# A change to a kernel

A Trainium2 kernel in raw Bass. Each change is traced through the code before it is run; then its result is given, and at the end why.

## The inputs

From the reference program:

~~~python
D_MODEL = 2048
BATCH = 1
SEQ = 256
DEPTH = 2
Q_BLOCK = 128
ROPE_THETA = 500000.0
ROPE_FRACTION_DENOM = 4
NORM_EPS = 1e-6
A_HEADS = 4
A_QK_DIM = 64
A_V_DIM = 128
B_HEADS = 4
B_HEAD_DIM = 128
IDX_HEADS = 8
IDX_DIM = 64
IDX_TOPK_MAX = 256
C_HEADS = 8
C_NOPE_DIM = 128
C_ROPE_DIM = 64
C_QK_DIM = C_NOPE_DIM + C_ROPE_DIM
C_V_DIM = 128
C_KV_RANK = 512
N_BRANCHES = 3
A_OUT = A_HEADS * A_V_DIM
B_OUT = B_HEADS * B_HEAD_DIM
C_OUT = C_HEADS * C_V_DIM
MIX_WIDTH = A_OUT + B_OUT + C_OUT
IN_WIDTHS = (
    A_HEADS * 2 * A_QK_DIM,
    A_HEADS * 2 * A_QK_DIM,
    A_OUT,
    B_HEADS * B_HEAD_DIM,
    B_HEAD_DIM,
    B_HEAD_DIM,
    IDX_HEADS * IDX_DIM,
    IDX_DIM,
    IDX_HEADS,
    C_HEADS * C_QK_DIM,
    C_KV_RANK,
    C_ROPE_DIM,
    N_BRANCHES * D_MODEL,
)
IN_WIDTH = sum(IN_WIDTHS)
D_FF = ((8 * D_MODEL + 3 * 256 - 1) // (3 * 256)) * 256
kernel_name = 'hybrid_gated_diff_dsa_mla_block'
_drawn_inputs = setup_inputs
def setup_inputs(seed: int = 0) -> dict:
    key = jax.random.key(seed)
    ks = jax.random.split(key, 20)
    def nrm(k, shape, scale):
        return jax.random.normal(k, shape, jnp.float32) * scale
    def gain(k, n):
        return 1.0 + 0.02 * jax.random.normal(k, (DEPTH, n), jnp.float32)
    return {
        'x': nrm(ks[0], (BATCH, SEQ, D_MODEL), 1.0),
        'attn_norm': gain(ks[1], D_MODEL),
        'w_in': nrm(ks[2], (DEPTH, D_MODEL, IN_WIDTH), D_MODEL ** -0.5),
        'a_q_norm': gain(ks[3], A_QK_DIM),
        'a_k_norm': gain(ks[4], A_QK_DIM),
        'a_lambda': nrm(ks[5], (DEPTH, 4, A_QK_DIM), 0.1),
        'a_sub_norm': gain(ks[6], A_V_DIM),
        'b_q_norm': gain(ks[7], B_HEAD_DIM),
        'b_k_norm': gain(ks[8], B_HEAD_DIM),
        'idx_k_norm': gain(ks[9], IDX_DIM),
        'c_q_norm': gain(ks[10], C_QK_DIM),
        'c_kv_norm': gain(ks[11], C_KV_RANK),
        'w_kv_b': nrm(ks[12], (DEPTH, C_KV_RANK, C_HEADS * (C_NOPE_DIM + C_V_DIM)), C_KV_RANK ** -0.5),
        'c_k_norm': gain(ks[13], C_QK_DIM),
        'w_branch': nrm(ks[14], (DEPTH, MIX_WIDTH, D_MODEL), MIX_WIDTH ** -0.5),
        'w_out': nrm(ks[15], (DEPTH, D_MODEL, D_MODEL), D_MODEL ** -0.5),
        'ffn_norm': gain(ks[16], D_MODEL),
        'w_gate_up': nrm(ks[17], (DEPTH, D_MODEL, 2 * D_FF), D_MODEL ** -0.5),
        'w_down': nrm(ks[18], (DEPTH, D_FF, D_MODEL), D_FF ** -0.5),
    }
def setup_inputs(seed=0):
    import zlib
    import numpy as np
    out = dict(_drawn_inputs(seed))
    spreads = {}
    factors = {'attn_norm': 3.419,
     'a_q_norm': 8.0,
     'a_k_norm': 8.0,
     'a_sub_norm': 7.711,
     'b_q_norm': 8.0,
     'b_k_norm': 8.0,
     'idx_k_norm': 6.831,
     'c_q_norm': 8.0,
     'c_kv_norm': 8.0,
     'c_k_norm': 8.0,
     'ffn_norm': 2.701}
    for name, (base, spread) in spreads.items():
        noise = np.random.default_rng([zlib.crc32(name.encode()), seed]).standard_normal(out[name].shape)
        drawn = base * np.exp(spread * noise) if base else spread * noise
        out[name] = __import__('jax').numpy.asarray(drawn.astype(out[name].dtype))
    for name, factor in factors.items():
        out[name] = (out[name] * factor).astype(out[name].dtype)
    return out
~~~

## The kernel

This version passes the check below. Parts that the changes do not touch are left out, as marked.

~~~python
import math
from contextlib import ExitStack, contextmanager
import numpy as np
import concourse.bass as bass
from concourse import mybir
from concourse.alu_op_type import AluOpType as ALU
F32 = mybir.dt.float32
F32R = mybir.dt.float32r
ACT = mybir.ActivationFunctionType
AX = mybir.AxisListType.X
ds = bass.ds
P = 128
SEQ, D, DEPTH = 256, 2048, 2
NT = SEQ // P
KT = D // P
A_HEADS, A_QK, A_V = 4, 64, 128
B_HEADS, B_DIM = 4, 128
I_HEADS, I_DIM = 8, 64
C_HEADS, C_NOPE, C_ROPE, C_V, C_RANK = 8, 128, 64, 128, 512
# ... lines 20 to 26 left out
AQ, AK, AV, BQ, BK, BV, IQ, IK, IW, CQ, CKV, CKR, GATES = [sum(W_COLS[:n]) for n in range(len(W_COLS) + 1)]
N = 512
KU = 2
RING = 4
UB = 8
PC = GATES // 10
PROJ1, PROJ2 = 6, 4
NG = 3 * D // N
NC = D // N
NF = D_FF // N
B_A = PROJ1 + PROJ2
B_KV = B_A + A_HEADS
B_C = B_KV + 1
B_BR = B_C + C_HEADS
B_OUT = B_BR + NC
# ... lines 42 to 46 left out
V_OUT, V_FF, V_DN, DVE_GROUPS = 3 * NC, 4 * NC, 4 * NC + 2 * NF, 5 * NC + 2 * NF
# ... lines 48 to 67 left out
class Steps:
    def __init__(self, eng, sem, mark):
        self.eng, self.sem, self.mark, self.base, self.n = eng, sem, mark, 0, 0
    def hold(self):
        self.eng.sem_inc(self.mark, 1)
    def __call__(self, ins, wait=True):
        self.n += 1
        ins.then_inc(self.sem, 1)
        if wait:
            self.eng.wait_ge(self.sem, self.base + self.n)
    @contextmanager
    def turn(self, i, count, stride):
# ... lines 80 to 83 left out
        self.eng.sem_inc(self.sem, stride - self.n)
        self.base, self.n = base, n + count * stride
def hybrid_trunk(nc, x, attn_norm, w_in, a_q_norm, a_k_norm, a_lambda, a_sub_norm, b_q_norm, b_k_norm,
# ... lines 87 to 90 left out
    gate_store = nc.dram_tensor("gate_store", (DEPTH * NG, P, NT * N), F32, kind="Internal").ap()
    with ExitStack() as ctx:
        def sb(name, shape, dt=F32):
            return ctx.enter_context(nc.sbuf_tensor(name, shape, dt))
        def sem(name):
            return ctx.enter_context(nc.semaphore(name))
        acc = ctx.enter_context(nc.psum_tensor("acc", [P, 8, 512], F32))
        xs = sb("xs", [P, NT, D])
        opa = [sb("opa_hi", [P, KT, SEQ], F32R), sb("opa_lo", [P, KT, SEQ], F32R)]
        opb = [sb("opb_hi", [P, KT, SEQ], F32R), sb("opb_lo", [P, KT, SEQ], F32R)]
        raw = sb("w_raw", [P, RING, KU, N])
        w_hi = sb("w_hi", [P, RING, KU, N], F32R)
        w_lo = sb("w_lo", [P, RING, KU, N], F32R)
        arena = sb("arena", [P, NT * (GATES + C_HEADS * (C_NOPE + C_V))])
        nat = sb("nat", [P, NT, N])
# ... lines 106 to 114 left out
        stats = sb("stats", [P, 48])
# ... lines 116 to 118 left out
        root_sb = sb("root_sb", [P, 48])
        lam = sb("lam", [P, 8])
        laminit = sb("laminit", [P, DEPTH, 2])
        iws = sb("iws", [P, NT, I_HEADS])
        top8 = sb("top8", [P, NT, 8])
        nmax = sb("nmax", [P, 2, NT])
        sums = sb("sums", [P, 2, NT])
        rsum = sb("rsum", [P, 2, NT])
        krot = sb("krot", [P, NT, C_ROPE])
        rck = sb("rck", [P, NT, C_HEADS])
# ... lines 129 to 135 stand in the diff
            return small[:, a:a + n]
        q_rows = part(0, NT * C_QK).rearrange("p (t n) -> p t n", t=NT)
        k_rows = part(384, NT * C_QK).rearrange("p (t n) -> p t n", t=NT)
        v_rows = part(768, NT * C_V).rearrange("p (t n) -> p t n", t=NT)
        qk_rows = part(0, 2 * NT * P).rearrange("p (m t n) -> p m t n", m=2, t=NT)
        bq_rows = part(1024, NT * P).rearrange("p (t n) -> p t n", t=NT)
        ik_rows = part(768, NT * P).rearrange("p (t n) -> p t n", t=NT)
# ... lines 143 to 149 left out
        t_row = part(0, NT * N).rearrange("p (t n) -> p t n", t=NT)
        sg = part(1024, NT * N).rearrange("p (t n) -> p t n", t=NT)
        gg = part(2048, NT * N).rearrange("p (t n) -> p t n", t=NT)
        raw_landed = [sem(f"raw_landed{s}") for s in range(RING)]
        hi_ready, lo_ready, unit_done = sem("hi_ready"), sem("lo_ready"), sem("unit_done")
        act_emptied, dve_emptied = sem("act_emptied"), sem("dve_emptied")
        const_landed, gains_landed, stored = sem("const_landed"), sem("gains_landed"), sem("stored")
        x_landed = [sem(f"x_landed{j}") for j in range(NC)]
        rope_landed, x_now = sem("rope_landed"), sem("x_now")
        pool_const, gcol_t, gains_free = sem("pool_const"), sem("gcol_t"), sem("gains_free")
        dve_step, dve_mark = sem("dve_step"), sem("dve_mark")
        var_ready, root_ready = sem("var_ready"), sem("root_ready")
        rx_ready, rs_ready = sem("rx_ready"), sem("rs_ready")
        gnow_ready = sem("gnow_ready")
        x_t, x_hi, x_lo = sem("x_t"), sem("x_hi"), sem("x_lo")
        m_rows, m_t, m_hi, m_lo = sem("m_rows"), sem("m_t"), sem("m_hi"), sem("m_lo")
        ckv_t, ckv_hi, ckv_lo = sem("ckv_t"), sem("ckv_hi"), sem("ckv_lo")
        ao_rows, ao_t, ao_hi, ao_lo = sem("ao_rows"), sem("ao_t"), sem("ao_hi"), sem("ao_lo")
        i_staged, i_t, i_sb, i_scored, i_relu, i_summed = (sem("i_staged"), sem("i_t"), sem("i_sb"),
                                                           sem("i_scored"), sem("i_relu"), sem("i_summed"))
        lam_dots, lam_exp = sem("lam_dots"), sem("lam_exp")
# ... lines 171 to 177 stand in the diff
            return l * (BLOCKS * UB) + blk * UB
        def bank(pair, t=None, n=N):
            return acc[:, 2 * pair:2 * pair + 2, 0:n] if t is None else acc[:, 2 * pair + t, 0:n]
        @block.sync
        def _(sp):
            def weights(w, k_units):
                return w.rearrange("l (u k p) n -> p (l u) k n", k=KU, p=P), k_units
            win, wkv, wbr, wout, wgu, wdn = (weights(w_in, UB), weights(w_kv_b, 2), weights(w_branch, UB),
                                             weights(w_out, UB), weights(w_gate_up, UB), weights(w_down, 2 * NF))
            def unit(n, m, w, l, u, col, width=N):
# ... lines 188 to 190 left out
                sp.dma_start(raw[:, slot:slot + 1, :, 0:width],
                             view[:, ds(l * per + u, 1), :, ds(col, width)]).then_inc(raw_landed[slot], 16)
# ... lines 193 to 198 left out
            for j in range(NC):
                sp.dma_start(xs[:, :, j * N:(j + 1) * N], x_rows[:, :, j * N:(j + 1) * N]).then_inc(x_landed[j], 16)
            with sp.Fori(0, DEPTH) as l:
                with sp.Fori(0, PROJ1) as c:
                    n = sp.snap(units(l, 0) + c * UB)
                    for m in range(UB):
                        unit(n, m, win, l, m, c * PC, PC)
                with sp.Fori(0, PROJ2) as c:
                    n = sp.snap(units(l, PROJ1) + c * UB)
                    for m in range(UB):
                        unit(n, m, win, l, m, (PROJ1 + PROJ2 - 1) * PC - c * PC, PC)
                with sp.Fori(0, A_HEADS) as c:
                    n = sp.snap(units(l, B_A) + c * UB)
                    for m in range(UB):
                        unit(n, m, win, l, m, GATES + c * N)
                for m in range(UB):
                    unit(units(l, B_KV), m, wkv, l, m % 2, (m // 2) * N)
                with sp.Fori(0, C_HEADS) as c:
                    n = sp.snap(units(l, B_C) + c * UB)
                    for m in range(UB):
                        unit(n, m, win, l, m, GATES + A_HEADS * N + c * N)
                with sp.Fori(0, NC) as c:
                    n = sp.snap(units(l, B_BR) + c * UB)
                    for m, u in enumerate((2, 3, 0, 1, 4, 5, 6, 7)):
                        unit(n, m, wbr, l, u, c * N)
                with sp.Fori(0, NC) as c:
                    n = sp.snap(units(l, B_OUT) + c * UB)
                    for m in range(UB):
                        unit(n, m, wout, l, m, c * N)
                with sp.Fori(0, NF) as c:
                    n = sp.snap(units(l, B_FF) + c * (2 * UB))
                    for m in range(2 * UB):
                        unit(n, m, wgu, l, m % UB, c * N + (m // UB) * D_FF)
                with sp.Fori(0, NF) as c:
# ... lines 233 to 235 left out
            sp.wait_ge(dve_emptied, CREDIT + DEPTH * DVE_GROUPS)
# ... lines 237 to 239 left out
        def _(pool):
            pool.memset(ident[:, :], 0.0).then_inc(pool_const, 1)
            pool.memset(causal[:, :], 0.0).then_inc(pool_const, 1)
            pool.memset(raw[:, :, :, PC:N], 0.0).then_inc(pool_const, 1)
# ... lines 244 to 258 left out
        def _(pe):
# ... lines 260 to 301 left out
            with pe.Fori(0, DEPTH) as l:
                for j in range(NC):
# ... lines 304 to 306 left out
                    rows_to_cols(2 * j, xs[:, :, j * N:(j + 1) * N]).then_inc(x_t, 1)
# ... lines 308 to 336 left out
                pe.wait_ge(act_emptied, l * ACT_GROUPS + (2 + PROJ1 + 2))
                rows_to_cols(4, proj[:, :, CKV:CKV + C_RANK]).then_inc(ckv_t, 1)
                A = head["a"]
                with pe.Fori(0, A_HEADS // 2) as i:
# ... lines 341 to 343 left out
                    for e in range(2):
# ... lines 345 to 362 left out
                        def a_out():
                            pe.wait_ge(A["p_sb"], h + (e + 1))
                            pe.wait_ge(A["o_out"], h + (e + 1))
# ... lines 366 to 376 left out
                B, C = head["b"], head["c"]
                pe.wait_ge(A["o_out"], (l + 1) * A_HEADS + 1)
                with pe.Fori(0, C_HEADS // 2) as i:
# ... lines 380 to 383 left out
                    for e in range(2):
                        pe.wait_ge(act_emptied, g + (e + 1))
                        def c_t():
                            pe.wait_ge(C["staged"], h + (e + 1))
# ... lines 388 to 395 left out
                            mm.then_inc(C["qk_t"], 1)
                        def c_scores():
                            pe.wait_ge(C["qk_sb"], h + (e + 1))
# ... lines 399 to 401 left out
                        def c_p_t():
                            pe.wait_ge(C["p_ready"], h + (e + 1))
                            probs_t(4, e_sb[:, 0], C["p_t"])
                        def c_out():
                            pe.wait_ge(C["p_sb"], h + (e + 1))
                            pe.wait_ge(C["o_out"], h + (e + 1))
# ... lines 408 to 423 left out
                        if e == 0:
                            pe.wait_ge(B["o_out"], hb + 1)
                        whole(n, e * UB, opa, e, after)
                def branches(n, j, after):
                    for r, (pair, k0, us) in enumerate(((0, 4, (0, 1)), (1, 0, (2, 3)), (3, 8, (4, 5, 6, 7)))):
                        pe.wait_ge(dve_emptied, l * DVE_GROUPS + j * 3 + (r + 1))
                        if after is first_chunk:
                            if r == 0:
                                pe.wait_ge(act_emptied, l * ACT_GROUPS + (ACT_GROUPS - 1 + 2))
                                pe.wait_ge(B["o_out"], (l + 1) * B_HEADS + 1)
# ... lines 434 to 436 left out
                            if r == 2:
                                pe.wait_ge(C["o_out"], (l + 1) * C_HEADS + 1)
# ... lines 439 to 442 left out
                def ao_cols():
                    pe.wait_ge(ao_rows, l + 1)
                    rows_to_cols(4, proj[:, :, 0:A_HEADS * A_V]).then_inc(ao_t, 1)
# ... lines 446 to 454 left out
                def x_cols(j):
                    pe.wait_ge(dve_emptied, l * DVE_GROUPS + (CREDIT + V_OUT + j + 1))
                    pe.wait_ge(x_lo, l * (2 * NC) + (NC + j))
                    rows_to_cols(4, xs[:, :, j * N:(j + 1) * N]).then_inc(x_t, 1)
                for j in range(NC):
                    pe.wait_ge(dve_emptied, l * DVE_GROUPS + (CREDIT + (V_OUT - 3 + j if j < 2 else V_OUT + j - 2) + 1))
# ... lines 461 to 474 left out
                def hidden_t(j):
                    pe.wait_ge(dve_emptied, l * DVE_GROUPS + (j * 2 + (CREDIT + V_FF + 2)))
# ... lines 477 to 483 left out
                for e in range(2):
                    pe.wait_ge(dve_emptied, l * DVE_GROUPS + (CREDIT + V_FF + e - 1))
                    whole(units(l, B_FF), e * UB, opb, e, {1: lambda: x_cols(NC - 1)} if e == 0 else {}, N,
                          need_ff if e == 0 else None)
                with pe.Fori(1, NF) as j:
                    n = pe.snap(units(l, B_FF) + j * (2 * UB))
                    for e in range(2):
                        pe.wait_ge(dve_emptied, l * DVE_GROUPS + j * 2 + (CREDIT + V_FF + e - 1))
# ... lines 492 to 495 left out
                def down(n, m0, kk, value, first, last, after={}):
                    pe.wait_ge(jit_lo, value)
                    for c in range(NC):
                        if first and c < 2:
                            pe.wait_ge(dve_emptied, l * DVE_GROUPS + (CREDIT + V_DN + c - 1))
                        if first and c == 2:
                            pe.wait_ge(h_sb, l * NF + (NF + 1))
                        for u in range(2):
                            unit(n, m0 + 2 * c + u, opa, 4 * (kk % 2) + KU * u, c, first and u == 0, last and u == 1)
                            if 2 * c + u in after:
                                after[2 * c + u]()
                down(units(l, B_DN), 0, 0, l * NF + 1, True, False, {1: lambda: hidden_t(NF - 1)})
                with pe.Fori(0, (NF - 3) // 2) as i:
                    n = pe.snap(units(l, B_DN + 1) + i * (2 * UB))
                    for e in range(2):
                        down(n, e * UB, 1 + e, l * NF + i * 2 + (e + 2), False, False)
                for e in range(2):
                    down(units(l, BLOCKS - 2 + e), 0, 1 + e, l * NF + (NF - 1 + e), False, e == 1)
        @block.scalar
        def _(act):
# ... lines 516 to 522 left out
            def through(n, nq, m0, after, units_=UB):
                for m in range(UB):
                    if m < units_:
                        hi(n, nq, m0 + m + RING)
                    if m in after:
                        after[m](n)
            def bases(l, blk, i=None, per=1):
                n, q = units(l, blk), l * (BLOCKS * UB * 4) + blk * UB * 4
                if i is None:
                    return n, q
                return act.snap(n + i * (per * UB)), act.snap(q + i * (per * UB * 4))
            def done(n, m):
                act.wait_ge(unit_done, n + (RING + m + 1))
            def root(value, v, r):
                act.wait_ge(var_ready, value)
                act.activation(r, v, ACT.Sqrt).then_inc(root_ready, 1)
            def split_hi(value, t_sem, dst, b0, gain, h_sem):
                act.wait_ge(t_sem, value)
                src = acc[:, b0:b0 + 2, :].rearrange("p b (k s) -> p (b k) s", s=SEQ)
                if gain is None:
                    copy(dst, src).then_inc(h_sem, 1)
                    return
                for k in range(4):
                    ins = copy(dst[:, k], src[:, k], gain[:, k:k + 1])
                ins.then_inc(h_sem, 1)
            def load_gains(l):
                at = 0
                for name, width in GAINS:
                    act.dma_start(gains[:, at:at + width],
                                  gain_of[name][ds(l, 1), :].to_broadcast([P, width])).then_inc(gains_landed, 16)
                    at += width
                act.dma_start(lamb, a_lambda.rearrange("l f d -> l (f d)")[ds(l, 1), :].to_broadcast([P, 4 * A_QK])
                              .rearrange("p (f d) -> p f d", f=4)).then_inc(gains_landed, 16)
            act.dma_start(rope_sb[:, :, :], rope_tab.rearrange("(t p) n -> p t n", p=P)).then_inc(rope_landed, 16)
            act.sem_inc(act_emptied, 2)
            act.wait_ge(pool_const, 6)
# ... lines 559 to 566 stand in the diff
                act.wait_ge(gnow_ready, l + 1)
                for j in range(NC):
                    split_hi(l * (2 * NC) + (j + 1), x_t, opa[0][:, 4 * j:4 * j + 4], 2 * j,
# ... lines 570 to 583 stand in the diff
                root(l * 4 + 2, stats[:, 0:44], root_sb[:, 0:44])
                with act.Fori(0, PROJ2 // 2) as i:
                    n, nq = bases(l, PROJ1, i, 2)
                    h = act.snap(l * PROJ2 + i * 2)
                    for e in range(2):
                        def pair_sb(n):
                            act.wait_ge(i_t, h + (e + 1))
                            copy(q_t, acc[:, 4, :])
# ... lines 592 to 596 left out
                        def leave(n):
                            leave_proj(n, e * UB + 7, e, (PROJ1 + PROJ2 - 1) * PC - e * PC - i * (2 * PC))
                        through(n, nq, e * UB, {4: pair_sb, 6: pair_relu, 7: leave})
                split_hi(l + 1, ckv_t, opb[0][:, 0:4], 4, gnow[:, 2 * KT:2 * KT + 4], ckv_hi)
                act.wait_ge(lam_dots, l + 1)
                act.activation(lam[:, 2:4], lam[:, 0:2], ACT.Exp).then_inc(lam_exp, 1)
                def save_gate(n, m, e, value, chunk, saved):
                    done(n, m)
                    act.wait_ge(gate_saved, saved)
# ... lines 606 to 608 left out
                    act.wait_ge(act_emptied, value)
                    act.dma_start(gate_store[ds(chunk, 1)].rearrange("a p n -> p (a n)"),
                                  nat.rearrange("p t n -> p (t n)")).then_inc(gate_saved, 16)
                def exps(S, value, maps):
                    act.wait_ge(S["maxed"], value)
# ... lines 614 to 618 left out
                A, B, C = head["a"], head["b"], head["c"]
                with act.Fori(0, A_HEADS // 2) as i:
                    n, nq = bases(l, B_A, i, 2)
                    h = act.snap(l * A_HEADS + i * 2)
                    for e in range(2):
# ... lines 624 to 629 left out
                        def a_o(n):
                            act.wait_ge(A["o_done"], h + (e + 1))
                            copy(proj[:, :, ds(AQ + i * (2 * A_V) + e * A_V, A_V)],
                                 acc[:, 7, 0:SEQ].rearrange("p (t n) -> p t n", t=NT)).then_inc(A["o_out"], 1)
                        def leave(n):
                            save_gate(n, e * UB + 7, e, l * ACT_GROUPS + i * 2 + (2 + G_A + e + 1),
                                      l * NG + i * 2 + e, l * (NG * 16) + i * 32 + (16 * e + 16))
# ... lines 637 to 639 left out
                        through(n, nq, e * UB, {1: a_qk_sb, 3: lambda n: exps(A, h + (e + 1), (0, 1)),
                                                5: a_p_sb, 7: a_o_leave})
                n, nq = bases(l, B_KV)
                def leave_kv(m):
                    j = m // 2
                    done(n, m)
                    copy(kv_rows[:, :, j * N:(j + 1) * N], bank(j % 2)).then_inc(act_emptied, 1)
                through(n, nq, 0, {m: (lambda n, m=m: leave_kv(m)) for m in (1, 3, 5, 7)})
                root(l * 4 + 3, stats[:, 0:42], root_sb[:, 0:42])
                with act.Fori(0, C_HEADS // 2) as i:
                    n, nq = bases(l, B_C, i, 2)
                    h = act.snap(l * C_HEADS + i * 2)
                    hb = act.snap(l * B_HEADS + i)
                    for e in range(2):
                        def c_qk_sb(n):
                            act.wait_ge(C["qk_t"], h + (e + 1))
                            half = C_QK // 2
                            copy(q_t[0:half, :], acc[0:half, 4, :])
                            copy(k_t[0:half, :], acc[0:half, 5, :]).then_inc(C["qk_sb"], 1)
                        def c_exps(n):
                            exps(C, h + (e + 1), (0,))
# ... lines 661 to 667 left out
                        def c_p_sb(n):
                            act.wait_ge(C["p_t"], h + (e + 1))
                            copy(p_t[:, 0], acc[:, 4, 0:KEYS]).then_inc(C["p_sb"], 1)
                        def b_exps(n):
                            exps(B, hb + 1, (1,))
                        def b_o(n):
                            act.wait_ge(B["o_done"], hb + 1)
                            copy(opb[0][:, ds(i + A_HEADS, 1), :].rearrange("p a s -> p (a s)"),
                                 acc[:, 5, 0:SEQ]).then_inc(B["o_hi"], 1)
                        def c_o(n):
                            act.wait_ge(C["o_done"], h + (e + 1))
                            copy(opb[0][:, ds(i * 2 + (A_HEADS + B_HEADS + e), 1), :].rearrange("p a s -> p (a s)"),
                                 acc[:, 7, 0:SEQ]).then_inc(C["o_hi"], 1)
                        def leave(n):
                            save_gate(n, e * UB + 7, e, l * ACT_GROUPS + i * 2 + (2 + G_C + e + 1),
                                      l * NG + i * 2 + (A_HEADS + e), l * (NG * 16) + i * 32 + (16 * (A_HEADS + e) + 16))
# ... lines 684 to 687 left out
                            c_p_sb(n)
                            if e == 0:
                                b_exps(n)
                        def leave_o(n):
                            leave(n)
                            c_o(n)
                        after = {2: c_qk_sb, 4: exps_sb, 6: p_b, 7: leave_o}
# ... lines 695 to 723 stand in the diff
                for j in range(NC):
                    n, nq = bases(l, B_OUT + j)
                    through(n, nq, 0, {1: (lambda n: merged_hi(l * NC + NC, NC - 1)) if j == 0 else
                                       (lambda n: x_hi_of(j - 1))})
                def sigmoids(n, m, value):
                    done(n, m)
                    act.wait_ge(dve_emptied, value)
                    for t in range(NT):
                        ins = act.activation(sg[:, t], bank(0, t), ACT.Sigmoid, scale=rx[:, 2 + t:3 + t])
                    ins.then_inc(sig_ready, 1)
                def hidden_sb(value, j):
                    act.wait_ge(h_t, value)
                    copy(hid_t[:, ds(j * 4, 4)], acc[:, 4:6, :].rearrange("p b (k s) -> p (b k) s", s=SEQ))\
                        .then_inc(h_sb, 1)
                n, nq = bases(l, B_FF)
                def first_ffn(n):
                    root(l * 4 + 4, stats[:, 0:2], root_sb[:, 0:2])
                def first_sig(n):
                    act.wait_ge(rx_ready, l * 2 + 2)
                    sigmoids(n, UB - 1, l * DVE_GROUPS + (CREDIT + V_FF))
                through(n, nq, 0, {1: lambda n: x_hi_of(NC - 1), 4: first_ffn, 7: first_sig})
                through(n, nq, UB, {})
                with act.Fori(1, NF - 1) as j:
                    n, nq = bases(l, B_FF, j, 2)
                    through(n, nq, 0, {1: lambda n: hidden_sb(l * NF + j, j - 1),
                                       7: lambda n: sigmoids(n, UB - 1, l * DVE_GROUPS + j * 2 + (CREDIT + V_FF))})
                    through(n, nq, UB, {})
                def jit(value, kk, slot):
                    act.wait_ge(h_sb, value)
                    copy(opa[0][:, 4 * slot:4 * slot + 4], hid_t[:, ds(kk * 4, 4)]).then_inc(jit_hi, 1)
                n, nq = bases(l, B_FF + 2 * (NF - 1))
                through(n, nq, 0, {1: lambda n: hidden_sb(l * NF + NF - 1, NF - 2), 4: lambda n: jit(l * NF + 2, 0, 0),
                                   7: lambda n: sigmoids(n, UB - 1, l * DVE_GROUPS + (2 * (NF - 1) + CREDIT + V_FF))})
                n, nq = bases(l, B_DN - 1)
                through(n, nq, 0, {4: lambda n: jit(l * NF + 3, 1, 1)})
                n, nq = bases(l, B_DN)
                through(n, nq, 0, {1: lambda n: hidden_sb(l * NF + NF, NF - 1)})
                with act.Fori(0, (NF - 3) // 2) as i:
                    n, nq = bases(l, B_DN + 1, i, 2)
                    for e in range(2):
                        through(n, nq, e * UB, {1: lambda n: jit(l * NF + i * 2 + (e + 4), i * 2 + (e + 2), e)})
                n, nq = bases(l, BLOCKS - 2)
                through(n, nq, 0, {1: lambda n: jit(l * NF + (NF + 1), NF - 1, 0)})
                n, nq = bases(l, BLOCKS - 1)
                through(n, nq, 0, {}, UB - RING)
        @block.vector
        def _(dve):
            step = Steps(dve, dve_step, dve_mark)
            def wait(s, v):
                dve.wait_ge(s, v)
# ... lines 774 to 799 left out
            def reciprocal_roots(value, n, out, ready):
                v, r, y, z = stats[:, 0:n], root_sb[:, 0:n], tmp[:, 0:n], tmp[:, 64:64 + n]
                wait(root_ready, value)
# ... lines 803 to 807 left out
            def chunk_squares(j):
                v = tmp[:, 0:NT * N].rearrange("p (t n) -> p t n", t=NT)
                c = xs[:, :, j * N:(j + 1) * N]
                step(tt(v, c, c, ALU.mult))
                step(dve.tensor_reduce(xsq[:, :, j], v, AX, ALU.add))
            def row_factors(l, which, value):
                step(dve.tensor_reduce(stats[:, 0:NT], xsq[:, :, :], AX, ALU.add))
                mean(0, NT, D).then_inc(var_ready, 1)
                wait(var_ready, value)
                reciprocal_roots(value, NT, rx[:, 2 * which:2 * which + 2], rx_ready)
                wait(rx_ready, l * 2 + which + 1)
            def split_lo(value, h_sem, hi_, lo_, b0, gain_, l_sem):
                wait(h_sem, value)
                src = acc[:, b0:b0 + 2, :].rearrange("p b (k s) -> p (b k) s", s=SEQ)
                if gain_ is None:
                    tt(lo_, src, hi_.bitcast(F32), ALU.subtract).then_inc(l_sem, 1)
                    return
                for k in range(4):
                    ins = dve.scalar_tensor_tensor(lo_[:, k], src[:, k], gain_[:, k:k + 1], hi_[:, k].bitcast(F32),
                                                   ALU.mult, ALU.subtract)
                ins.then_inc(l_sem, 1)
            def softmax_in(S, value, b0, maps, scale, mask):
                m0, m1 = maps[0], maps[-1] + 1
                k = m1 - m0
                wait(S["scored"], value)
# ... lines 833 to 839 left out
            def softmax_out(S, value, m):
                wait(S["exped"], value)
# ... lines 842 to 852 left out
            dve.sem_inc(gains_free, 1)
            dve.sem_inc(i_summed, 1)
            dve.sem_inc(head["a"]["o_out"], 1)
            dve.sem_inc(head["b"]["o_out"], 1)
            dve.sem_inc(head["c"]["o_out"], 1)
            dve.sem_inc(gate_saved, 16)
            wait(gcol_t, 1)
            step(dve.tensor_copy(gcol[:, :], acc[:, 7, 0:72]))
            wait(pool_const, 6)
# ... lines 862 to 869 stand in the diff
                A, B, C = head["a"], head["b"], head["c"]
                step(dve.tensor_copy(gnow[:, 0:KT], gcol[:, ds(l * KT, KT)]), False)
                step(dve.tensor_copy(gnow[:, KT:2 * KT], gcol[:, ds(l * KT + DEPTH * KT, KT)]), False)
                step(dve.tensor_copy(gnow[:, 2 * KT:], gcol[:, ds(l * 4 + 2 * DEPTH * KT, 4)]))
                dve.sem_inc(gnow_ready, 1)
                row_stats = l * 4 + 1
# ... lines 876 to 881 stand in the diff
                dots = tmp[:, 0:2 * A_QK].rearrange("p (f d) -> p f d", f=2)
                step(tt(dots, lamb[:, 0::2], lamb[:, 1::2], ALU.mult))
                dve.tensor_reduce(lam[:, 0:2], dots, AX, ALU.add).then_inc(lam_dots, 1)
                step(dve.tensor_scalar(gains[:, GSUB:GSUB + A_V], gains[:, GSUB:GSUB + A_V],
                                       laminit[:, ds(l, 1), 1:2].rearrange("p a b -> p (a b)"), None, ALU.mult))
                def projected(block):
                    wait(act_emptied, l * ACT_GROUPS + (2 + block + 1))
                s_a = stats[:, 0:32].rearrange("p (t h) -> p t h", t=NT)
                projected(AK // PC)
                squares(heads(proj[:, :, AQ:AK], 8), s_a[:, :, 0:8])
                projected(AV // PC)
                squares(heads(proj[:, :, AK:AV], 8), s_a[:, :, 8:16])
                projected(BK // PC)
                squares(heads(proj[:, :, BQ:BK], 4), stats[:, 34:42].rearrange("p (t h) -> p t h", t=NT))
                squares(heads(proj[:, :, BK:BV], 1), stats[:, 42:44].rearrange("p (t h) -> p t h", t=NT))
                projected(PROJ1 - 1)
                squares(heads(proj[:, :, IK:IW], 1), stats[:, 32:34].rearrange("p (t h) -> p t h", t=NT))
# ... lines 899 to 920 left out
                with dve.Fori(0, PROJ2) as i, step.turn(i, PROJ2, 64):
                    dve.tensor_copy(bq_rows, proj[:, :, ds(IQ + i * P, P)]).then_inc(i_staged, 1)
                    a4 = heads(proj[:, :, ds(AQ + i * (4 * A_QK), 4 * A_QK)], 4)
                    g4 = gains[:, ds(GA + i * A_QK, A_QK)].unsqueeze(1).unsqueeze(1).to_broadcast([P, NT, 4, A_QK])
                    normed(a4, 4, A_QK, r_a[:, :, ds(i * 4, 4)], g4, ROT["a"], ROPE_AT["a"])
                    b1 = heads(proj[:, :, ds(BQ + i * B_DIM, B_DIM)], 1)
                    normed(b1, 1, B_DIM, r_bq[:, :, ds(i, 1)], gain(GBQ, B_DIM, 1), ROT["b"], ROPE_AT["b"])
                    wait(i_relu, l * PROJ2 + i + 1)
                    for m in range(2):
                        for t, (a, b) in enumerate(SEG):
                            ins = dve.scalar_tensor_tensor(score_i[:, a:b], s_sb[:, m, a:b],
                                                           iws[:, t, ds(i * 2 + m, 1)], score_i[:, a:b],
# ... lines 933 to 945 left out
                with dve.Fori(0, A_HEADS) as i, step.turn(i, A_HEADS, 64):
                    h = l * A_HEADS + i
                    wait(A["o_out"], h + 1)
                    for m, at in enumerate((AQ, AK)):
                        step(dve.tensor_copy(qk_rows[:, m], proj[:, :, ds(at + i * P, P)]), False)
                    dve.tensor_copy(v_rows, proj[:, :, ds(AV + i * P, P)]).then_inc(A["staged"], 1)
# ... lines 952 to 973 left out
                wait(A["o_out"], (l + 1) * A_HEADS + 1)
# ... lines 975 to 988 left out
                step(tt(s_ck, s_ck, stats[:, 44:46].unsqueeze(2).to_broadcast([P, NT, C_HEADS]), ALU.mult))
                step(tt(s_ck, s_ck, stats[:, 42:44].unsqueeze(2).to_broadcast([P, NT, C_HEADS]), ALU.add))
# ... lines 991 to 998 left out
                step(tt(rck[:, :, :], r_ck, r_kv.unsqueeze(2).to_broadcast([P, NT, C_HEADS]), ALU.mult))
                step.hold()
                with dve.Fori(0, C_HEADS // 2) as i, step.turn(i, C_HEADS // 2, 64):
                    h = l * C_HEADS + i * 2
                    hb = l * B_HEADS + i
                    def stage_c(e):
                        j = i * 2 + e
                        wait(C["o_out"], h + (e + 1))
                        q4, k4 = q_rows.unsqueeze(2), k_rows.unsqueeze(2)
                        step(tt(q4, heads(proj[:, :, ds(CQ + i * (2 * C_QK) + e * C_QK, C_QK)], 1),
                                bc(r_cq2[:, :, ds(j, 1)], C_QK), ALU.mult))
                        step(tt(k4[:, :, :, 0:C_ROPE], krot[:, :, :].unsqueeze(2), bc(r_ck[:, :, ds(j, 1)], C_ROPE), ALU.mult), False)
                        step(tt(k4[:, :, :, C_ROPE:], kv[:, :, ds(j, 1), 0:C_NOPE], bc(rck[:, :, ds(j, 1)], C_NOPE), ALU.mult), False)
                        step(tt(v_rows.unsqueeze(2), kv[:, :, ds(j, 1), C_NOPE:], bc(r_kv.unsqueeze(2), C_V), ALU.mult), False)
                        step(tt(q4, q4, gain(GCQ, C_QK, 1), ALU.mult))
                        rope(q4, 1, C_ROPE, ROPE_AT["c"])
                        tt(k4[:, :, :, C_ROPE:], k4[:, :, :, C_ROPE:], gain(GCK + C_ROPE, C_NOPE, 1), ALU.mult)\
                            .then_inc(C["staged"], 1)
                    def out_lo(S, value, b, kt):
                        wait(S["o_hi"], value)
                        at = ds(kt, 1)
                        tt(opb[1][:, at, :], acc[:, b:b + 1, 0:SEQ], opb[0][:, at, :].bitcast(F32), ALU.subtract)\
                            .then_inc(S["o_out"], 1)
                    stage_c(0)
                    dve.tensor_copy(bq_rows, proj[:, :, ds(BQ + i * B_DIM, B_DIM)]).then_inc(B["staged"], 1)
                    softmax_in(C, h + 1, 6, (0,), C_QK ** -0.5, causal[:, :])
                    softmax_out(C, h + 1, 0)
                    softmax_in(B, hb + 1, 5, (1,), B_DIM ** -0.5, score_i[:, :])
                    softmax_out(B, hb + 1, 1)
                    out_lo(C, h + 1, 7, i * 2 + (A_HEADS + B_HEADS))
                    stage_c(1)
                    softmax_in(C, h + 2, 6, (0,), C_QK ** -0.5, causal[:, :])
                    softmax_out(C, h + 2, 0)
                    out_lo(B, hb + 1, 5, i + A_HEADS)
                    out_lo(C, h + 2, 7, i * 2 + (A_HEADS + B_HEADS + 1))
                ao = heads(proj[:, :, 0:A_HEADS * A_V], A_HEADS)
                step(tt(ao, ao, bc(r_ao, A_V), ALU.mult))
                step(tt(ao, ao, gain(GSUB, A_V, A_HEADS), ALU.mult))
                dve.sem_inc(gains_free, 1)
# ... lines 1038 to 1047 stand in the diff
                        step(tt(m_, m_, t_row, ALU.add))
                    if r == 2:
# ... lines 1050 to 1066 stand in the diff
                    c = slice(j * N, (j + 1) * N)
                    tt(xs[:, :, c], xs[:, :, c], bank(j % 2), ALU.add).then_inc(dve_emptied, 1)
                    wait(dve_emptied, l * DVE_GROUPS + (CREDIT + V_OUT + j + 1))
                    split_lo(l * (2 * NC) + (NC + j + 1), x_hi, opb[0][:, 4 * j:4 * j + 4], opb[1][:, 4 * j:4 * j + 4],
                             4, gnow[:, KT + 4 * j:KT + 4 * j + 4], x_lo)
                    chunk_squares(j)
                row_factors(l, 1, l * 4 + 4)
                def gate_part(j, e0):
# ... lines 1075 to 1081 left out
                    wait(dve_emptied, e0 + (CREDIT + V_FF + 1))
# ... lines 1083 to 1091 left out
                def jit(value, kk, slot):
                    wait(jit_hi, value)
                    s = slice(4 * slot, 4 * slot + 4)
                    tt(opa[1][:, s], hid_t[:, ds(kk * 4, 4)], opa[0][:, s].bitcast(F32), ALU.subtract).then_inc(jit_lo, 1)
                step.hold()
                with dve.Fori(0, NF - 1) as j, step.turn(j, NF - 1, 16):
                    n = dve.snap(units(l, B_FF) + j * (2 * UB))
                    gate_part(j, dve.snap(l * DVE_GROUPS + j * 2))
                    up_part(j, n)
                jit(l * NF + 1, 0, 0)
                gate_part(NF - 1, l * DVE_GROUPS + 2 * (NF - 1))
                jit(l * NF + 2, 1, 1)
                up_part(NF - 1, units(l, B_FF + 2 * (NF - 1)))
                with dve.Fori(0, (NF - 3) // 2) as i:
                    for e in range(2):
                        jit(l * NF + i * 2 + (e + 3), i * 2 + (e + 2), e)
                jit(l * NF + NF, NF - 1, 0)
                for j in range(NC):
                    wait(unit_done, units(l, BLOCKS - 1) + (RING + 2 * j + 2))
                    c = slice(j * N, (j + 1) * N)
# ... lines 1112 to 1118 stand in the diff
def kernel(**inputs):
    import numpy as _np
    import concourse.bacc as _bacc
    from concourse import mybir as _mybir
    from concourse.bass_utils import run_bass_kernel_spmd as _run
    nc = _bacc.Bacc("TRN2", target_bir_lowering=False, num_devices=1, dynamic_dma_scratch_size=1024)
    arrays, args = {}, []
    named = [(name, inputs[name]) for name in _INS] + [("rope_tab", rope_table())]
    for name, value in named:
        a = _np.ascontiguousarray(value)
# ... lines 1129 to 1135 left out
~~~

## The check

Each version is built for the chip and then run in the instruction-level simulator with its race detector on. The run must end, and the outputs must be finite and agree with the reference within bounds. A version can fail by a data race, a semaphore race, a deadlock, NaN or inf, wrong values, a read of memory that it has not written, or a refusal by the build. The simulator fills memory that was never written with NaN and refuses most reads of bytes that still belong to an earlier tile.

## Change 1, to the kernel above

~~~diff
--- before.py
+++ after.py
@@ -129,7 +129,9 @@
         proj = arena[:, 0:NT * GATES].rearrange("p (t n) -> p t n", t=NT)
         kv = arena[:, NT * GATES:].rearrange("p (t h n) -> p t h n", t=NT, h=C_HEADS)
         kv_rows = arena[:, NT * GATES:].rearrange("p (t n) -> p t n", t=NT)
-        gates = arena[:, 0:NC * 3 * NT * N].rearrange("p (j b n) -> p j b n", j=NC, b=3)
+        gates = arena[:, A_HEADS * A_V:A_HEADS * A_V + 13 * NT * N].rearrange("p (k n) -> p k n", n=NT * N)
+        BRANCH_ORDER = (1, 0, 2)
+        FIRST_PIECES = (0, 5, 1)
         hid_t = arena[:, 0:4 * NF * SEQ].rearrange("p (k s) -> p k s", k=4 * NF)
         lamb = small[:, 3840:4096].rearrange("p (f d) -> p f d", f=4)
         def part(a, n):
@@ -171,7 +173,8 @@
         head = {h: {n: sem(f"{h}_{n}") for n in ("staged", "qk_t", "qk_sb", "scored", "maxed", "exped", "p_ready",
                                                   "p_t", "p_sb", "o_done", "o_hi", "o_out")} for h in "abc"}
         gate_saved = sem("gate_saved")
-        gate_first, gate_rest, gate_open = sem("gate_first"), sem("gate_rest"), sem("gate_open")
+        gate_back = [sem(f"gate_back{r}") for r in range(3)]
+        gate_open = sem("gate_open")
         sig_ready, h_t, h_sb, jit_hi, jit_lo = (sem("sig_ready"), sem("h_t"), sem("h_sb"), sem("jit_hi"), sem("jit_lo"))
         block = ctx.enter_context(nc.Block())
         def units(l, blk):
@@ -559,8 +562,6 @@
             act.sem_inc(m_lo, 1)
             act.sem_inc(h_sb, 1)
             with act.Fori(0, DEPTH) as l:
-                act.wait_ge(gains_free, l + 1)
-                load_gains(l)
                 n, nq = bases(l, 0)
                 hi(n, nq, 0)
                 hi(n, nq, 1)
@@ -570,14 +571,18 @@
                              gnow[:, 4 * j:4 * j + 4], x_hi)
                     if j < RING - 2:
                         hi(n, nq, j + 2)
-                root(l * 4 + 1, stats[:, 0:2], root_sb[:, 0:2])
+                act.wait_ge(gains_free, l + 1)
+                load_gains(l)
                 def leave_proj(n, m, pair, col):
                     done(n, m)
                     act.wait_ge(rx_ready, l * 2 + 1)
                     for t in range(NT):
                         ins = copy(proj[:, t, ds(col, PC)], bank(pair, t, PC), rx[:, t:t + 1])
                     ins.then_inc(act_emptied, 1)
-                with act.Fori(0, PROJ1 // 2) as i:
+                through(n, nq, 0, {5: lambda n: root(l * 4 + 1, stats[:, 0:2], root_sb[:, 0:2]),
+                                   7: lambda n: leave_proj(n, 7, 0, 0)})
+                through(n, nq, UB, {7: lambda n: leave_proj(n, UB + 7, 1, PC)})
+                with act.Fori(1, PROJ1 // 2) as i:
                     n, nq = bases(l, 0, i, 2)
                     for e in range(2):
                         through(n, nq, e * UB, {7: lambda n: leave_proj(n, e * UB + 7, e, i * (2 * PC) + e * PC)})
@@ -695,29 +700,49 @@
                         if e == 1:
                             after[5] = b_o
                         through(n, nq, e * UB, after)
-                def load_gates(n):
-                    act.wait_ge(C["o_out"], (l + 1) * C_HEADS + 1)
-                    act.wait_ge(gate_saved, (l + 1) * (NG * 16) + 16)
-                    src = gate_store[ds(l * NG, NG)].rearrange("(b j) p n -> p j b n", j=NC)
-                    act.dma_start(gates[:, 0:1], src[:, 0:1]).then_inc(gate_first, 16)
-                    for j in range(1, NC):
-                        act.dma_start(gates[:, j:j + 1], src[:, j:j + 1]).then_inc(gate_rest, 16)
-                def open_gates(n, j, s, value):
-                    act.wait_ge(s, value)
-                    g = gates[:, j].rearrange("p b n -> p (b n)")
+                def load_gate(r, piece, j):
+                    act.dma_start(gates[:, ds(piece, 1)].rearrange("p k n -> p (k n)"),
+                                  gate_store[ds(l * NG + BRANCH_ORDER[r] * NC + j, 1)].rearrange("a p n -> p (a n)"))\
+                        .then_inc(gate_back[r], 16)
+                def open_piece(r):
+                    act.wait_ge(gate_back[r], l * (NC * 16) + 16)
+                    g = gates[:, FIRST_PIECES[r]]
                     act.activation(g, g, ACT.Sigmoid).then_inc(gate_open, 1)
+                def open_chunk(j):
+                    for r in range(3):
+                        act.wait_ge(gate_back[r], l * (NC * 16) + j * 16 + 16)
+                    g = gates[:, ds(4 * j - 2, 3)].rearrange("p k n -> p (k n)")
+                    act.activation(g, g, ACT.Sigmoid).then_inc(gate_open, 3)
                 def merged_hi(value, j):
                     split_hi(value, m_t, opa[0][:, ds(j * 4, 4)], 4, None, m_hi)
+                def ao_first(n):
+                    split_hi(l + 1, ao_t, opb[0][:, 0:4], 4, None, ao_hi)
+                    act.wait_ge(C["o_out"], (l + 1) * C_HEADS + 1)
+                    load_gate(2, FIRST_PIECES[2], 0)
+                def all_saved(n):
+                    act.wait_ge(gate_saved, (l + 1) * (NG * 16) + 16)
+                    open_piece(0)
+                def open_and_load_1(n):
+                    open_piece(1)
+                    load_gate(0, 2, 1)
+                def open_and_load_2(n):
+                    open_piece(2)
+                    load_gate(1, 3, 1)
+                load_gate(0, FIRST_PIECES[0], 0)
+                load_gate(1, FIRST_PIECES[1], 0)
                 n, nq = bases(l, B_BR)
-                through(n, nq, 0, {0: lambda n: split_hi(l + 1, ao_t, opb[0][:, 0:4], 4, None, ao_hi), 1: load_gates,
-                                   5: lambda n: open_gates(n, 0, gate_first, l * 16 + 16)})
-                with act.Fori(1, NC) as j:
+                through(n, nq, 0, {0: ao_first, 1: all_saved, 2: open_and_load_1, 4: open_and_load_2,
+                                   6: lambda n: load_gate(2, 4, 1)})
+                with act.Fori(1, NC - 1) as j:
                     n, nq = bases(l, B_BR, j)
-                    def open_rolled(n):
-                        act.wait_ge(gate_rest, l * (16 * (NC - 1)) + 16 * (NC - 1))
-                        g = gates[:, ds(j, 1)].rearrange("p a b n -> p (a b n)")
-                        act.activation(g, g, ACT.Sigmoid).then_inc(gate_open, 1)
-                    through(n, nq, 0, {1: lambda n: merged_hi(l * NC + j, j - 1), 3: open_rolled})
+                    def open_and_load(n):
+                        open_chunk(j)
+                        load_gate(0, 4 * j + 2, j + 1)
+                    through(n, nq, 0, {1: lambda n: merged_hi(l * NC + j, j - 1), 2: open_and_load,
+                                       4: lambda n: load_gate(1, 4 * j + 3, j + 1),
+                                       6: lambda n: load_gate(2, 4 * j + 4, j + 1)})
+                n, nq = bases(l, B_OUT - 1)
+                through(n, nq, 0, {1: lambda n: merged_hi(l * NC + NC - 1, NC - 2), 3: lambda n: open_chunk(NC - 1)})
                 def x_hi_of(j):
                     split_hi(l * (2 * NC) + (NC + j + 1), x_t, opb[0][:, 4 * j:4 * j + 4], 4,
                              gnow[:, KT + 4 * j:KT + 4 * j + 4], x_hi)
@@ -862,8 +887,6 @@
             for j in range(NC):
                 wait(x_landed[j], 16)
                 dve.sem_inc(x_now, 1)
-            for j in range(NC):
-                chunk_squares(j)
             LAYER = 1500
             step.hold()
             with dve.Fori(0, DEPTH) as l, step.turn(l, DEPTH, LAYER):
@@ -876,6 +899,8 @@
                 for j in range(NC):
                     split_lo(l * (2 * NC) + (j + 1), x_hi, opa[0][:, 4 * j:4 * j + 4], opa[1][:, 4 * j:4 * j + 4],
                              2 * j, gnow[:, 4 * j:4 * j + 4], x_lo)
+                for j in range(NC):
+                    chunk_squares(j)
                 row_factors(l, 0, row_stats)
                 wait(gains_landed, (l + 1) * (16 * (len(GAINS) + 1)))
                 wait(rope_landed, 16)
@@ -1038,10 +1063,11 @@
                 dve.sem_inc(ao_rows, 1)
                 split_lo(l + 1, ao_hi, opb[0][:, 0:4], opb[1][:, 0:4], 4, None, ao_lo)
                 m_ = nat[:, :, :]
-                def merge_part(j, n, e0, r):
-                    b, pair, last = ((1, 0, 1), (0, 1, 3), (2, 3, 7))[r]
+                def merge_part(j, n, e0, r, piece):
+                    pair, last = ((0, 1), (1, 3), (3, 7))[r]
                     wait(unit_done, n + (RING + last + 1))
-                    gate = gates[:, ds(j, 1), b:b + 1].rearrange("p a b (t n) -> p (a b t) n", t=NT)
+                    wait(gate_open, l * (NC * 3) + j * 3 + (r + 1))
+                    gate = gates[:, ds(piece, 1)].rearrange("p k (t n) -> p (k t) n", t=NT)
                     tt(t_row if r else m_, bank(pair), gate, ALU.mult).then_inc(dve_emptied, 1)
                     wait(dve_emptied, e0 + (CREDIT + r + 1))
                     if r == 1:
@@ -1050,17 +1076,14 @@
                         tt(m_, m_, t_row, ALU.add).then_inc(m_rows, 1)
                 def merged_lo(value, j):
                     split_lo(value, m_hi, opa[0][:, ds(j * 4, 4)], opa[1][:, ds(j * 4, 4)], 4, None, m_lo)
-                wait(gate_open, l * NC + 1)
                 for r in range(3):
-                    merge_part(0, units(l, B_BR), l * DVE_GROUPS, r)
+                    merge_part(0, units(l, B_BR), l * DVE_GROUPS, r, FIRST_PIECES[r])
                 with dve.Fori(1, NC) as j, step.turn(j - 1, NC - 1, 16):
                     n = dve.snap(units(l, B_BR) + j * UB)
                     e0 = dve.snap(l * DVE_GROUPS + j * 3)
                     merged_lo(l * NC + j, j - 1)
-                    wait(gate_open, l * NC + j + 1)
-                    merge_part(j, n, e0, 0)
-                    merge_part(j, n, e0, 1)
-                    merge_part(j, n, e0, 2)
+                    for r in range(3):
+                        merge_part(j, n, e0, r, j * 4 + (r - 2))
                 merged_lo(l * NC + NC, NC - 1)
                 for j in range(NC):
                     wait(unit_done, units(l, B_OUT + j) + (RING + UB))
@@ -1112,7 +1135,6 @@
                     tt(xs[:, :, c], xs[:, :, c], bank(j), ALU.add).then_inc(dve_emptied, 1)
                     wait(dve_emptied, l * DVE_GROUPS + (CREDIT + V_DN + j + 1))
                     dve.sem_inc(x_now, 1)
-                    chunk_squares(j)
 _INS = ['x', 'attn_norm', 'w_in', 'a_q_norm', 'a_k_norm', 'a_lambda', 'a_sub_norm', 'b_q_norm', 'b_k_norm',
         'idx_k_norm', 'c_q_norm', 'c_kv_norm', 'w_kv_b', 'c_k_norm', 'w_branch', 'w_out', 'ffn_norm',
         'w_gate_up', 'w_down']
~~~

### Trace

1. The hunks in order.
 - `gates` becomes 13 pieces of 1024 fp32 at arena offset 512, with `BRANCH_ORDER` and `FIRST_PIECES`.
 - `gate_first` and `gate_rest` give way to `gate_back[0..2]`; `gate_open` stays.
 - ACT: `load_gains` moves behind the x splits. `root(l*4+1)` moves into block 0 of the projections, which is peeled with block 1. The `Fori` starts at 1.
 - ACT: gate loads become single pieces, opened per piece for chunk 0 and per chunk later. The branch loop becomes first, 1..2, last.
 - DVE: `chunk_squares` leaves the prologue and the layer end, and goes after the `split_lo` calls.
 - DVE: `merge_part` takes a piece and waits on `gate_open` per branch.

2. Arena arithmetic. The input widths give AK=512, AV=1024, BQ=1536, BK=2048, IQ=2304, CQ=2888, CKV=4424, GATES=5000, PC=500. The arena has 2*(5000+2048)=14096 columns. `proj` t=0 is 0..4999, t=1 is 5000..9999, kv is 10000..14095. Piece k covers 512+1024k to 1535+1024k. The last ends at 13823, in bounds.

3. Which pieces hit the attention output `proj[:, :, 0:512]`, at 0..511 and 5000..5511? Piece 4 (4608..5631) does; piece 5 (5632..6655) and piece 0 (512..1535) do not. Piece 4 is loaded at m=6 of the first block. By then `ao_first` has passed `split_hi(l + 1, ao_t, ...)`, so PE has finished reading those rows. `ao_rows` precedes that, so DVE's in-place scaling is done too. No overlap remains.

4. Do the two early loads, pieces 0 and 5, overwrite live data? Piece 0 is t=0 columns 512..1535 (AK, AV). Piece 5 is t=1 columns 632..1655 (AK, AV and part of BQ head 0). AK and AV are copied by DVE in the A loop before `staged`. BQ head 0 is copied at i=0 of the C loop. ACT reaches the loads only after its last `c_o`, which waited on `C["o_done"]` for head 7, and after `b_o`, which waited on `B["o_done"]`. Those waits follow the staged copies through PE. Closed.

5. Piece 1 (t=0 1536..2559: BQ, BK, BV, some IQ) includes BQ head 3. Its load follows `act.wait_ge(C["o_out"], (l + 1) * C_HEADS + 1)`. The credit is 1, so that means all eight C outputs of the layer. DVE issues the last `out_lo(C, h + 2...)` after `out_lo(B, hb + 1...)`, which waited for `o_hi`. All B and C reads are over. Pieces 2, 3, 6, 7, 8, 10, 11, 12 come later still, kv included.

6. Are the saved gates in DRAM when read back? Early loads read chunks l*12+4 and l*12+0; `ao_first` reads l*12+8. The last `save_gate` (i=3, e=1) waits for l*192+96+80+16 = l*192+192. With the credit of 16 that is 11 complete saves, chunks 0..10. Only chunk 11 can be in flight. `all_saved` waits for l*192+208, all twelve, before any j=1 load. Chunk 11 is read for j=3. Closed.

7. Can DVE overwrite `nat` while the last save reads it? `m_ = nat` is first written in `merge_part(0,...,0)`. It waits for `gate_open` l*12+1, which comes from `open_piece(0)`, and `all_saved` calls that after the full `gate_saved` wait. The ordering lost with `load_gates` is restored.

8. `gate_back[r]`. Each gets 4 loads a layer, 64 counts. The Trainium skill's DMA page warns that two DMAs in flight on one semaphore can fill each other's count. First block: load (0, j=1) at m=2 follows `open_piece(0)`; (1, j=1) at m=4 follows `open_piece(1)`; (2, j=1) at m=6 follows `open_piece(2)`. At j=1 and 2, `open_chunk(j)` waits for all three at l*64+16j+16 before loads j+1. At most one is in flight per semaphore. Values: l=1, j=3 waits for 128, the total.

9. Piece indices. Loads `4*j+2, +3, +4` at j=1 give 6, 7, 8 for chunk 2; at j=2, 10, 11, 12 for chunk 3. Opening `ds(4*j-2, 3)` gives 2..4, 6..8, 10..12. DVE's `j*4+(r-2)` gives the same. Chunk 0 uses 0, 5, 1 on both sides. Branches 1, 0, 2 match the old b column, and pairs and lasts (0,1), (1,3), (3,7) are unchanged. Piece 9 is never read.

10. `gate_open`: 1+1+1, then 3 per chunk, 12 a layer. DVE waits for l*12+3j+r+1; l=1, j=3, r=2 is 24, the total. `then_inc(gate_open, 3)` is on a compute instruction. The Trainium skill's overview page states compute semaphores increment by 1. Does the build refuse 3? Printed increments attached to compute are all 1; larger ones are `sem_inc` or DMA. No printed line shows a refusal, and the printed code does not settle it. It stays a risk.

11. Deadlock in the branch phase. Block 0, m=4 opens r=2 after `hi` of unit 8, which can need no later than unit 4 of slot 0. Unit 4 is in PE's r=2 group and waits for `dve_emptied` l*DVE_GROUPS+3, met by earlier work and credit, and for `o_out`. No merge of this chunk is needed. For j=1, `merged_hi` at m=1 waits for `m_t`, from merge r=2 of chunk 0, whose gate opened in block 0. Chunk j opens at m=2, before its merges need it. The last block opens at m=3. `merged_hi` values l*4+1..3 then l*4+4 are complete.

12. Projection start. ACT emits `hi` 0..3, splits, then `load_gains`, then block 0. The root waits at m=5. `hi` of unit 9 needs PE up to unit 5 at most, which needs `x_lo` from DVE; DVE issues those splits before `chunk_squares`. DVE then raises `var_ready`, ACT answers, `rx_ready` follows, and `leave_proj` at m=7 proceeds. `load_gains` waits for `gains_free` l+1: the prologue increment for l=0, layer 0's `dve.sem_inc(gains_free, 1)` for l=1. DVE waits for the gains only after `row_factors`, whose root ACT gives after issuing the loads. No cycle.

13. The peeled blocks pass columns 0 and 500, pairs 0 and 1; `Fori(1, 3)` continues at 1000. `done(n, 15)` and `hi(n, nq, UB+m+RING)` use the base of block 0, as i=0 did. No block is lost.

14. `chunk_squares`: 8 steps leave the layer's end and 8 enter at its beginning, so the 1500 stride still fits. The prologue's 8 are dropped before `turn`. At l=0, xs is complete through `wait(x_landed[j], 16)`; at l=1 through the `dve_emptied` wait after each update. `xsq` is filled for all j before `row_factors`, with step waits. PE's transposes only read xs.

15. `hid_t` (0..11263) overlaps gate pieces, but its first write depends on `h_t`, after all merges and the output projection. Next layer's proj writes come after `jit` has read it. Semaphores grow by one.

16. The riskiest new access is piece 4 over the attention output, closed by `split_hi(l + 1, ao_t, ...)` before m=6. Every count and range closes; what remains open is the increment of 3 on an activation. The forecast is that the version passes.

Verdict before the run: it passes the check (chance of passing: 80 in 100).

### Result

The version passed the check.

## Why change 1 passed

A near version failed with a semaphore race:

~~~text
SemaphoreRace: Activation (I-5667) waits for semaphore $187 gate_back0 >= 16, which can be met by Activation (I-5615) (incremented it to 16) and also by Activation (I-5658) (incremented it to 32): on hardware the wait may pass after either.
~~~

From that version to this one:

~~~diff
--- before.py
+++ after.py
@@ -722,22 +722,24 @@
                 def all_saved(n):
                     act.wait_ge(gate_saved, (l + 1) * (NG * 16) + 16)
+                    open_piece(0)
+                def open_and_load_1(n):
+                    open_piece(1)
                     load_gate(0, 2, 1)
-                def open_two(n):
-                    open_piece(0)
-                    open_piece(1)
+                def open_and_load_2(n):
+                    open_piece(2)
+                    load_gate(1, 3, 1)
                 load_gate(0, FIRST_PIECES[0], 0)
                 load_gate(1, FIRST_PIECES[1], 0)
                 n, nq = bases(l, B_BR)
-                through(n, nq, 0, {0: ao_first, 1: all_saved, 2: open_two, 3: lambda n: load_gate(1, 3, 1),
-                                   5: lambda n: load_gate(2, 4, 1), 6: lambda n: open_piece(2)})
+                through(n, nq, 0, {0: ao_first, 1: all_saved, 2: open_and_load_1, 4: open_and_load_2,
+                                   6: lambda n: load_gate(2, 4, 1)})
                 with act.Fori(1, NC - 1) as j:
                     n, nq = bases(l, B_BR, j)
-                    def hi_and_load(n):
-                        merged_hi(l * NC + j, j - 1)
-                        load_gate(0, 4 * j + 2, j + 1)
                     def open_and_load(n):
                         open_chunk(j)
-                        load_gate(1, 4 * j + 3, j + 1)
-                    through(n, nq, 0, {1: hi_and_load, 3: open_and_load, 5: lambda n: load_gate(2, 4 * j + 4, j + 1)})
+                        load_gate(0, 4 * j + 2, j + 1)
+                    through(n, nq, 0, {1: lambda n: merged_hi(l * NC + j, j - 1), 2: open_and_load,
+                                       4: lambda n: load_gate(1, 4 * j + 3, j + 1),
+                                       6: lambda n: load_gate(2, 4 * j + 4, j + 1)})
                 n, nq = bases(l, B_OUT - 1)
                 through(n, nq, 0, {1: lambda n: merged_hi(l * NC + NC - 1, NC - 2), 3: lambda n: open_chunk(NC - 1)})
~~~

The change most easily breaks at `gate_back`. Each of its three semaphores counts several gate loads, and the loads are issued from ACT with `then_inc(gate_back[r], 16)`. In the passing version, `open_piece(0)` waits for 16 at m=1 before `load_gate(0, 2, 1)` is issued at m=2. `open_piece(1)` at m=2 precedes `load_gate(1, 3, 1)` at m=4, and `open_piece(2)` at m=4 precedes `load_gate(2, 4, 1)` at m=6. In the loop, `open_chunk(j)` waits on all three before any load for j+1. So one load at most is outstanding per semaphore.

The near version put `load_gate(0, 2, 1)` in `all_saved` at m=1 and `open_piece(0)` in `open_two` at m=2. The message gives increments to 16 (I-5615) and 32 (I-5658) for `gate_back0 >= 16`. The wait I-5667 is that of `open_piece(0)` at l=0, since every other wait on `gate_back[0]` is for 32 or more. The same inversion stood at `load_gate(2, 4, 1)` before `open_piece(2)`, and in `hi_and_load` before `open_chunk(j)`; the message names neither.

The deciding rule is in the message. The Trainium skill's DMA page agrees: with two DMAs sharing a semaphore, the later one's engine completions can fill the earlier one's count.

The trace in hindsight. The forecast was right. Step 8 decided it: it cites the shared-semaphore warning, pairs each load with the wait before it, and reaches 64+48+16 = 128 correctly. Step 16 ranks piece 4 as the riskiest access, while the near run broke on the order step 8 closed. Step 11 rests on left-out lines: "met by earlier work and credit" needs the value of `CREDIT`, which is not printed. Step 12 relies partly on unseen PE lines. The pass settles step 10's doubt for the build and the simulator, which accept `then_inc(gate_open, 3)` on an activation; a run of that increment on a chip is not run.

To carry over. When a bulk load is split into several DMAs that count on one semaphore, check for each wait that every load on that semaphore which it does not count is ordered after the wait, or after the increments that it counts, in the peeled block and in the loop.
